# A change to a kernel

A Trainium2 kernel in Tile for eight cores. Each change is traced through the code before it is run; then its result is given, and at the end why.

## The inputs

From the reference program:

~~~python
D_MODEL = 2048
BATCH = 1
SEQ = 1024
DEPTH = 1
D_MIX = D_MODEL
CONV_K = 4
S5_WIDTH = D_MIX // 4
S5_GROUP = 16
S5_NGROUPS = S5_WIDTH // S5_GROUP
S5_STATE = 64
S5_DT_MIN = 1e-3
S5_DT_MAX = 1e-1
ML_HEADS = 4
ML_DV = 192
ML_DQK = ML_DV // 2
ML_WIDTH = ML_HEADS * ML_DV
ML_QK_DIM = ML_HEADS * ML_DQK
ML_CHUNK = 64
SSD_WIDTH = D_MIX - S5_WIDTH - ML_WIDTH
SSD_HEADDIM = 64
SSD_HEADS = SSD_WIDTH // SSD_HEADDIM
SSD_GROUPS = 4
SSD_RATIO = SSD_HEADS // SSD_GROUPS
SSD_STATE = 128
SSD_CHUNK = 128
SSD_CONV_DIM = SSD_WIDTH + 2 * SSD_GROUPS * SSD_STATE
SSD_DT_MIN = 1e-3
SSD_DT_MAX = 1e-1
IN_SIZES = (S5_WIDTH, S5_WIDTH,
            2 * ML_QK_DIM, ML_WIDTH,
            ML_HEADS, ML_HEADS, ML_WIDTH,
            ML_WIDTH,
            SSD_CONV_DIM, SSD_HEADS, SSD_WIDTH)
N_IN = sum(IN_SIZES)
DEEPNORM_ALPHA = (2.0 * DEPTH) ** 0.25
DEEPNORM_BETA = (8.0 * DEPTH) ** -0.25
EPS = 1e-5
kernel_name = 'hybrid_s5_mlstm_ssd_parallel_heads'
~~~

The reference program's inputs, by name, type and shape, before any split over the cores:

~~~text
x: bfloat16 [1, 1024, 2048]
w_in: bfloat16 [1, 2048, 6676]
w_out: bfloat16 [1, 2048, 2048]
ln_g: bfloat16 [1, 2048]
ln_b: bfloat16 [1, 2048]
s5_lambda_re: bfloat16 [1, 32, 64]
s5_lambda_im: bfloat16 [1, 32, 64]
s5_log_step: bfloat16 [1, 32]
s5_b_re: bfloat16 [1, 32, 64, 16]
s5_b_im: bfloat16 [1, 32, 64, 16]
s5_c_re: bfloat16 [1, 32, 16, 64]
s5_c_im: bfloat16 [1, 32, 16, 64]
s5_d: bfloat16 [1, 512]
s5_w_glu: bfloat16 [1, 512, 512]
s5_b_glu: bfloat16 [1, 512]
ml_conv_w: bfloat16 [1, 4, 768]
ml_conv_b: bfloat16 [1, 768]
ml_i_bias: bfloat16 [1, 4]
ml_f_bias: bfloat16 [1, 4]
ml_norm_g: bfloat16 [1, 768]
ssd_conv_w: bfloat16 [1, 4, 1792]
ssd_conv_b: bfloat16 [1, 1792]
ssd_dt_bias: bfloat16 [1, 12]
ssd_a_log: bfloat16 [1, 12]
ssd_d: bfloat16 [1, 12]
ssd_norm_g: bfloat16 [1, 768]
~~~

## The kernel

This version passes the check below. Parts that the changes do not touch are left out, as marked.

~~~python
import numpy as np
import concourse.bass as bass
from concourse import mybir
from concourse.libnrt import (PhysicalAddress, get_dma_mask_from_physical, logical_to_physical_core_id)
from concourse.kernels.custom_comms.subchip_allgather import plan as pair_plan
from concourse.kernels.custom_comms.operand import DstId, remote_transfer
A = mybir.ActivationFunctionType
OP = mybir.AluOpType
BF = mybir.dt.bfloat16
F32 = mybir.dt.float32
RG = [list(range(8))]
D = 2048
T = 1024
ALPHA = 2.0 ** 0.25
EPS = 1e-5
C_U, C_ZS5, C_Q, C_K, C_V = 0, 512, 1024, 1408, 1792
C_I, C_F, C_O, C_Z = 2560, 2564, 2568, 3336
C_X, C_B, C_C, C_DT, C_ZS = 4104, 4872, 5384, 5896, 5908
HT = 512
NH = 2
BIG = 1.0e30
MAGIC = 12582912.0
TWO_PI = 6.283185
def input_shard_spec():
    return {}
def kernel(tc, ins, outs):
# ... lines 27 to 29 left out
    half = pid % 2
    V, S, P, G, SY = nc.vector, nc.scalar, nc.tensor, nc.gpsimd, nc.sync
    ds = bass.ds
# ... lines 33 to 44 left out
    with ExitStack() as es:
        es.enter_context(nc.allow_non_contiguous_dma(reason="parameter columns"))
        es.enter_context(nc.allow_low_precision(reason="bf16 activations"))
        cp = es.enter_context(tc.tile_pool(name="cp", bufs=1))
        ep_cm = tc.tile_pool(name="ep", bufs=1, side="right")
        ep = ep_cm.__enter__()
        st = ep
        dr = es.enter_context(tc.tile_pool(name="dr", bufs=2, space=bass.MemoryType.DRAM))
        psA = es.enter_context(tc.tile_pool(name="psA", bufs=3, space=bass.MemoryType.PSUM))
        psS = es.enter_context(tc.tile_pool(name="psS", bufs=1, space=bass.MemoryType.PSUM))
        psB = es.enter_context(tc.tile_pool(name="psB", bufs=4, space=bass.MemoryType.PSUM))
        def bank(dt=F32, n=512):
            return psB.tile([128, n], dt, name="pb", tag="pb")
        xt = [cp.tile([128, 8, T], BF, name="xt%d" % i) for i in range(2)]
        def xk(k, a, b):
            return xt[k // 8][:, k % 8, a:b]
        cst = cp.tile([128, 512], F32, name="cst")
        S.dma_start(out=cst[:], in_=cdram[:])
        wBC = ep.tile([128, 16, 128], BF, name="wBC")
        wQK = ep.tile([128, 16, 96], BF, name="wQK")
        wX = ep.tile([128, 16, 103], BF, name="wX")
        wU = ep.tile([128, 16, 128], BF, name="wU")
        wT = cp.tile([128, 16, 384], BF, name="wT")
        def wload(eng, t, o, n, col, k0=0, k1=16):
            eng.dma_start(out=t[:, k0:k1, o:o + n], in_=wr[:, k0:k1, ds(col, n)])
        def xload(eng, k):
            eng.dma_start_transpose(out=xt[k // 8][:, k % 8:k % 8 + 1, :], in_=x[:, k * 128:(k + 1) * 128])
# ... lines 72 to 88 left out
        NI = 17
        iot = st.tile([128, NI], F32, name="iot")
        G.iota(iot[:, 0:8], pattern=[[-1, 8]], base=7, channel_multiplier=0, allow_small_or_imprecise_dtypes=True)
        G.iota(iot[:, 8:17], pattern=[[1, 9]], base=0, channel_multiplier=0, allow_small_or_imprecise_dtypes=True)
        iok = st.tile([128, 129], F32, name="iok")
        G.iota(iok[:], pattern=[[1, 129]], base=0, channel_multiplier=0, allow_small_or_imprecise_dtypes=True)
        identf, trif, negm, onesf = cst[:, 0:128], cst[:, 128:256], cst[:, 256:384], cst[:, 384:512]
        identb = cp.tile([128, 128], BF, name="identb")
        V.tensor_copy(out=identb[:], in_=identf)
        NPAR = 64
        pbs, pars = [], []
        for i in range(4):
            pbi = st.tile([128, NPAR], BF, name="pb16%d" % i)
            V.memset(pbi[:], 0.0)
            pbs.append(pbi)
            pars.append(cp.tile([128, NPAR], F32, name="par%d" % i))
        def sect(c):
            return 0 if c < 25 else (1 if c < 34 else (2 if c < 40 else 3))
        def cload(p0, n, col, ap, eng=None):
            (eng or G).dma_start(out=pbs[sect(col)][p0:p0 + n, col:col + ap.shape[-1]], in_=ap)
        def conv_load(p0, n, col, wname, bname, c0):
            cload(p0, n, col, ins[wname][0][:, ds(c0, n)].rearrange("k c -> c k"))
        PLR, PLI, PST, PSD, PBG, PGM, PGS = 34, 36, 38, 40, 44, 48, 54
# ... lines 112 to 119 left out
        sB = st.tile([128, 2, 2, 16], BF, name="sB")
        for ri, nm in ((0, "s5_b_re"), (1, "s5_b_im")):
            G.dma_start(out=sB[:, ri], in_=ins[nm][0][ds(pid * 4, 4)].rearrange("(a g) p c -> (g p) a c", a=2))
        sC = st.tile([64, 2, 2, 64], BF, name="sC")
# ... lines 124 to 127 left out
        PQ, PK, PX, PB, PC = 0, 5, 10, 15, 20
        convb = {"Q": [(0, 96, "ml_conv_b", half * 384 + head * 96)],
                 "X": [(0, 64, "ssd_conv_b", ssd_main), (64, 96, "ssd_conv_b", ssd_shr)]}
        browB = ep.tile([1, 128], BF, name="browB")
        G.dma_start(out=browB[:], in_=ins["ssd_conv_b"][:, ds(half * 512 + head * 128 + 768, 128)])
        browQ = {}
        for nm, n in (("Q", 96), ("X", 96)):
            dg = ep.tile([128, 4, n], BF, name="dg" + nm)
# ... lines 136 to 142 left out
        conv_load(64, 32, PX, "ssd_conv_w", "ssd_conv_b", ssd_shr)
        def bload(col, ap):
            n = ap.shape[-1]
            G.dma_start(out=pbs[sect(col)][:, col:col + n], in_=ap.partition_broadcast(128))
        PI, PA, PD, PS = 25, 29, 31, 33
# ... lines 148 to 158 left out
        def pc(c, n=1, p=128):
            return pars[sect(c)][0:p, c:c + n]
        V.tensor_copy(out=pars[2][:], in_=pbs[2][:])
        V.tensor_scalar(out=pars[0][:, 0:25], in0=pbs[0][:, 0:25], scalar1=0.5, scalar2=None, op0=OP.mult)
        step = st.tile([128, 2], F32, name="step")
        S.activation(out=step[:], in_=pc(PST, 2), func=A.Exp)
        sre = st.tile([128, 2], F32, name="sre")
        V.tensor_mul(out=sre[:], in0=pc(PLR, 2), in1=step[:])
        sim = st.tile([128, 2], F32, name="sim")
        V.tensor_mul(out=sim[:], in0=pc(PLI, 2), in1=step[:])
        def frac(out, in_, off=0.0):
            t = st.tile(list(in_.shape), F32, name="frt", tag="frt%d" % (in_.free_size()))
            if off:
                V.tensor_scalar(out=out, in0=in_, scalar1=off, scalar2=None, op0=OP.add)
                in_ = out
            V.tensor_scalar(out=t[:], in0=in_, scalar1=MAGIC, scalar2=MAGIC, op0=OP.add, op1=OP.subtract)
            V.tensor_tensor(out=out, in0=in_, in1=t[:], op=OP.subtract)
        turn = st.tile([128, 2], F32, name="turn")
        V.tensor_scalar(out=turn[:], in0=sim[:], scalar1=float(1.0 / (2 * np.pi)), scalar2=None, op0=OP.mult)
        frac(turn[:], turn[:])
        ang = st.tile([128, 2, NI], F32, name="ang")
        V.tensor_tensor(out=ang[:], in0=iot[:].unsqueeze(1).to_broadcast([128, 2, NI]),
                        in1=turn[:].unsqueeze(2).to_broadcast([128, 2, NI]), op=OP.mult)
        frac(ang[:], ang[:])
        mag = st.tile([128, 2, NI], F32, name="mag")
        V.tensor_tensor(out=mag[:], in0=iot[:].unsqueeze(1).to_broadcast([128, 2, NI]),
                        in1=sre[:].unsqueeze(2).to_broadcast([128, 2, NI]), op=OP.mult)
        S.activation(out=mag[:], in_=mag[:], func=A.Exp)
        r8 = cp.tile([128, 2], F32, name="r8")
        S.activation(out=r8[:], in_=sre[:], func=A.Exp, scale=8.0)
        t8 = st.tile([128, 2], F32, name="t8")
        V.tensor_scalar(out=t8[:], in0=turn[:], scalar1=8.0, scalar2=None, op0=OP.mult)
        frac(t8[:], t8[:])
        angk = st.tile([128, 2, 129], F32, name="angk")
        V.tensor_tensor(out=angk[:], in0=iok[:].unsqueeze(1).to_broadcast([128, 2, 129]),
                        in1=t8[:].unsqueeze(2).to_broadcast([128, 2, 129]), op=OP.mult)
        frac(angk[:], angk[:])
        angc = st.tile([128, 2, NI], F32, name="angc")
        frac(angc[:], ang[:], 0.25)
        angkc = st.tile([128, 2, 129], F32, name="angkc")
        frac(angkc[:], angk[:], 0.25)
        pw = st.tile([128, 2, 2, NI], F32, name="pw")
        S.activation(out=pw[:, 0], in_=angc[:], func=A.Sin, scale=TWO_PI)
        S.activation(out=pw[:, 1], in_=ang[:], func=A.Sin, scale=TWO_PI)
        cosk = cp.tile([128, 2, 129], F32, name="cosk")
        S.activation(out=cosk[:], in_=angkc[:], func=A.Sin, scale=TWO_PI)
        sink = cp.tile([128, 2, 3, 129], F32, name="sink")
        last_sin = S.activation(out=sink[:, :, 0], in_=angk[:], func=A.Sin, scale=TWO_PI)
        V.tensor_scalar(out=sink[:, :, 1], in0=sink[:, :, 0], scalar1=-1.0, scalar2=None, op0=OP.mult)
# ... lines 208 to 210 left out
        q1 = st.tile([128, 8, 2], F32, name="q1")
        lr, li = pc(PLR, 2), pc(PLI, 2)
        V.tensor_scalar(out=q1[:, 0], in0=pw[:, 0, :, 9], scalar1=-1.0, scalar2=None, op0=OP.add)
        lbi = pw[:, 1, :, 9]
        V.tensor_mul(out=q1[:, 1], in0=lr, in1=lr)
        V.tensor_mul(out=q1[:, 2], in0=li, in1=li)
        V.tensor_add(out=q1[:, 1], in0=q1[:, 1], in1=q1[:, 2])
        V.reciprocal(out=q1[:, 1], in_=q1[:, 1])
        V.tensor_mul(out=q1[:, 2], in0=q1[:, 0], in1=lr)
        V.tensor_mul(out=q1[:, 3], in0=lbi, in1=li)
        V.tensor_add(out=q1[:, 2], in0=q1[:, 2], in1=q1[:, 3])
        V.tensor_mul(out=q1[:, 2], in0=q1[:, 2], in1=q1[:, 1])
        V.tensor_mul(out=q1[:, 3], in0=lbi, in1=lr)
        V.tensor_mul(out=q1[:, 4], in0=q1[:, 0], in1=li)
        V.tensor_sub(out=q1[:, 3], in0=q1[:, 3], in1=q1[:, 4])
        V.tensor_mul(out=q1[:, 3], in0=q1[:, 3], in1=q1[:, 1])
        qr = q1[:, 2].unsqueeze(2).to_broadcast([128, 2, 16])
        qi = q1[:, 3].unsqueeze(2).to_broadcast([128, 2, 16])
        bb = st.tile([128, 2, 2, 16], F32, name="bb")
        bt = st.tile([128, 2, 16], F32, name="bt")
        V.tensor_mul(out=bb[:, 0], in0=sB[:, 0], in1=qr)
        V.tensor_mul(out=bt[:], in0=sB[:, 1], in1=qi)
        V.tensor_sub(out=bb[:, 0], in0=bb[:, 0], in1=bt[:])
        bt2 = st.tile([128, 2, 16], F32, name="bt2")
        V.tensor_mul(out=bb[:, 1], in0=sB[:, 0], in1=qi)
        V.tensor_mul(out=bt2[:], in0=sB[:, 1], in1=qr)
        V.tensor_add(out=bb[:, 1], in0=bb[:, 1], in1=bt2[:])
        cT = st.tile([128, 2, 2, 16], F32, name="cT")
# ... lines 239 to 245 left out
        Bp = st.tile([128, 2, 2, 240], BF, name="Bp")
        V.memset(Bp[:], 0.0)
        CPz = st.tile([128, 2, 2, 256], BF, name="CPz")
# ... lines 249 to 251 left out
        VT = st.tile([128, 2, 2, 128], BF, name="VT")
        ta = st.tile([128, 9, 16], F32, name="ta")
        tb = st.tile([128, 9, 16], F32, name="tb")
        for pr in range(2):
            def pwb(ri, lo, n):
                return pw[:, ri, pr, lo:lo + n].unsqueeze(2).to_broadcast([128, n, 16])
            def mb(t, ri, n):
                return t[:, ri, pr].unsqueeze(1).to_broadcast([128, n, 16])
# ... lines 260 to 273 left out
        CPO = cp.tile([128, 2, 4, 128], BF, name="CPO")
# ... lines 275 to 278 left out
        Vs = cp.tile([128, 2, 2, 128], BF, name="Vs")
# ... lines 280 to 284 left out
        Tg = cp.tile([128, 4, 128], BF, name="Tg")
        hd = st.tile([128, 4], F32, name="hd")
        V.tensor_scalar(out=hd[:], in0=pbs[3][:, PSD:PSD + 4], scalar1=0.5, scalar2=None, op0=OP.mult)
# ... lines 288 to 297 left out
        Mext = cp.tile([128, 1 + T], F32, name="Mext")
        V.memset(Mext[:, 0:1], 0.0)
        Fc = cp.tile([128, 9], F32, name="Fc")
        V.memset(Fc[:, 0:1], 0.0)
        zcol = cp.tile([128, 1], F32, name="zcol")
        V.memset(zcol[:], 0.0)
        wO = cp.tile([128, 16, 1024], BF, name="wO")
        wG = cp.tile([128, 4, 512], BF, name="wG")
        wor = ins["w_out"][0].rearrange("(k p) n -> p k n", p=128)
        def proj_ch(wt, m, h, pool=None):
            ps = psA.tile([128, HT], F32, name="pa", tag="pa") if pool is None else pool.tile([128, HT], F32, name="s5p", tag="s5p")
            for k in range(16):
                P.matmul(out=ps[0:m, :], lhsT=wt[:, k, 0:m], rhs=xk(k, h * HT, (h + 1) * HT),
                         start=(k == 0), stop=(k == 15))
            return ps
        def pair_gather(cx, i, dst, src):
            for arm in tc.SwitchCoreId([mybir.EngineType.Pool], n=128):
                me = pair_plan(2, 0)[arm.pa.phys]
                trs = []
                for w in me.writes:
                    pa = PhysicalAddress.from_phys(w.dst)
                    trs.append(remote_transfer(dst_ids=[DstId(rid=pa.rid, pnc=pa.pnc)], dma_engine_mask=w.engines,
                                               remote_sem=cx.sems[i].sem, src=src[:], dst=dst[:, me.rank]))
                cx.remote_dma_fused(trs)
            cx.wait_inc(cx.sems[i], 16, acquire=[dst[:]])
        cin, dgs = {}, {}
        onesb = ep.tile([1, HT], BF, name="onesb")
        V.memset(onesb[:], 1.0)
        V.tensor_scalar(out=browB[:], in0=browB[:], scalar1=0.5, scalar2=None, op0=OP.mult)
        for nm, n, pcol in (("B", 128, PB), ("Q", 96, PQ), ("X", 96, PX)):
            kk_ = n if n == 128 else n + 1
            t = ep.tile([128, 3 + T], BF, name="cin" + nm)
            V.memset(t[:, 0:3], 0.0)
            dg = browQ[nm] if n < 128 else ep.tile([128, 4, n], BF, name="dg" + nm)
# ... lines 332 to 338 left out
        def conv_silu(nm, ps, pcol, h, out):
            t, n, kk_ = cin[nm]
            o = h * HT
            with tc.issue_after(last_sin.ins):
                S.activation(out=t[0:n, 3 + o:3 + o + HT], in_=ps[0:n, :], func=A.Copy)
            pcv = bank()
            for kk in range(4):
                ke = kk_ if kk == 3 else n
                P.matmul(out=pcv[0:n, :], lhsT=dgs[nm][0:ke, kk], rhs=t[0:ke, o + kk:o + kk + HT], start=(kk == 0),
                         stop=(kk == 3 and n < 128))
            if n == 128:
                P.matmul(out=pcv[:], lhsT=browB[:], rhs=onesb[:], start=False, stop=True)
            th = ep.tile([128, HT], BF, name="th", tag="th", bufs=2)
            S.activation(out=th[0:n, :], in_=pcv[0:n, :], func=A.Tanh)
            V.scalar_tensor_tensor(out=out, in0=th[0:n, :], scalar=1.0, in1=pcv[0:n, :], op0=OP.add, op1=OP.mult)
        pr2 = [cp.tile([128, 2, T], BF, name="pr2%d" % h) for h in range(2)]
        xs_ = []
        for h in range(NH):
            xsnd = ep.tile([128, T], BF, name="xsnd%d" % h)
# ... lines 358 to 363 left out
        with tc.collective(replica_groups=RG, shared_outs=[pr2[0][:], pr2[1][:]], sems=3) as cx:
            passed = cx.remote_sem_update_broadcast(cx.sems[2]).ins
            for h in range(NH):
                if h:
                    conv_silu("B", psb[h], PB, h, xs_[h][:, 0:HT])
                conv_silu("Q", psq[h], PQ, h, xs_[h][0:96, HT:T])
                pair_gather(cx, h, pr2[h], xs_[h])
            cx.wait_inc(cx.sems[2], passed.remote_sem_inc(), acquire_for_writing=[pr2[0][:]])
        G.tensor_copy(out=wG[0:1, 0, 0:1], in_=pr2[1][0:1, 0, 0:1])
        SY.dma_start(out=wG[:], in_=ins["s5_w_glu"][0].rearrange("(k p) n -> p k n", p=128))
        for kk in range(8):
            G.tensor_copy(out=wO[0:1, 2 * kk, 0:1], in_=pr2[1][0:1, 0, 0:1])
            SY.dma_start(out=wO[:, 2 * kk:2 * kk + 2], in_=wor[:, 2 * kk:2 * kk + 2, ds(half * 1024, 1024)])
        Bc = [pr2[h][:, 0, 0:HT] for h in range(2)]
        Cc = [pr2[h][:, 1, 0:HT] for h in range(2)]
        qc = [pr2[h][0:96, 0, HT:T] for h in range(2)]
        kc = [pr2[h][0:96, 1, HT:T] for h in range(2)]
        xc = cp.tile([128, T], BF, name="xc")
        gt = cp.tile([128, 8, 4], F32, name="gt")
        for h in range(NH):
            psx = proj_ch(wX, 103, h)
            grow = ep.tile([7, HT], F32, name="grow", tag="y2")
            S.activation(out=grow[:], in_=psx[96:103, :], func=A.Copy)
            conv_silu("X", psx, PX, h, xc[0:96, h * HT:(h + 1) * HT])
            pgt = bank(F32, 28)
            for c in range(4):
                P.transpose(out=pgt[:, 7 * c:7 * c + 7], in_=grow[:, c * 128:(c + 1) * 128], identity=identf[0:7, 0:7])
            pgv = pgt[:].rearrange("p (c g) -> p c g", c=4)
            gts = gt[:, 4 * h:4 * h + 4]
            V.tensor_copy(out=gts[:, :, 0:1], in_=pgv[:, :, 0:1])
            V.tensor_scalar(out=gts[:, :, 1:2], in0=pgv[:, :, 4:5], scalar1=-1.0, scalar2=None, op0=OP.mult)
            V.tensor_copy(out=gts[:, :, 2:3], in_=pgv[:, :, ds(half + 5, 1)])
            V.tensor_copy(out=gts[:, :, 3:4], in_=pgv[:, :, ds((half + 1) % 2 + 5, 1)])
        V.tensor_copy(out=pars[1][:], in_=pbs[1][:])
        gsgn = cp.tile([128, 4], F32, name="gsgn")
        V.memset(gsgn[:], 1.0)
        V.memset(gsgn[:, 1:2], -1.0)
        gbias = cp.tile([128, 4], F32, name="gbias")
        V.tensor_mul(out=gbias[:], in0=pc(PI, 4), in1=gsgn[:])
        gcoef = cp.tile([128, 3], F32, name="gcoef")
        V.memset(gcoef[:], -1.0)
        aexp = st.tile([128, 2], F32, name="aexp")
        S.activation(out=aexp[:], in_=pc(PA, 2), func=A.Exp)
        V.tensor_scalar(out=gcoef[:, 1:3], in0=aexp[:], scalar1=-1.0, scalar2=None, op0=OP.mult)
        V.tensor_add(out=gt[:], in0=gt[:], in1=gbias[:].unsqueeze(1).to_broadcast([128, 8, 4]))
        ga = ep.tile([128, 8, 3], F32, name="ga")
        S.activation(out=ga[:], in_=gt[:, :, 1:4], func=A.Abs)
        S.activation(out=ga[:], in_=ga[:], func=A.Exp, scale=-1.0)
        S.activation(out=ga[:], in_=ga[:], func=A.Ln, bias=1.0)
        sp = cp.tile([128, 8, 3], F32, name="sp")
        V.scalar_tensor_tensor(out=sp[:], in0=gt[:, :, 1:4], scalar=0.0, in1=ga[:], op0=OP.max, op1=OP.add)
        vals = ep.tile([128, 8, 3], F32, name="vals")
        V.tensor_mul(out=vals[:], in0=sp[:], in1=gcoef[:].unsqueeze(1).to_broadcast([128, 8, 3]))
        pg = bank(F32, 48)
        vf = vals[:].rearrange("p a b -> p (a b)")
        P.matmul(out=pg[:, 0:24], lhsT=trif, rhs=vf, start=True, stop=True)
        P.matmul(out=pg[:, 24:48], lhsT=onesf, rhs=vf, start=True, stop=True)
        cum = cp.tile([128, 16, 3], F32, name="cum")
        V.tensor_copy(out=cum[:].rearrange("p a b -> p (a b)"), in_=pg[:])
        cw, tot = cum[:, 0:8], cum[:, 8:16]
        V.tensor_tensor_scan(out=Fc[:, 1:9], data0=tot[:, :, 0], data1=zcol[:].to_broadcast([128, 8]), initial=0.0,
                             op0=OP.add, op1=OP.add)
        Ft = cp.tile([128, 8], F32, name="Ft")
        V.tensor_add(out=Ft[:], in0=cw[:, :, 0], in1=Fc[:, 0:8])
        bj = cp.tile([128, 8], F32, name="bj")
        V.tensor_sub(out=bj[:], in0=gt[:, :, 0], in1=Ft[:])
        SC = float(96 ** -0.5)
        lnsc = cp.tile([128, 1], F32, name="lnsc")
        V.memset(lnsc[:], float(np.log(96 ** -0.5)))
        Dm, Ct, qt = [], [], []
        diagD = cp.tile([96, 96], BF, name="diagD")
        V.tensor_scalar(out=diagD[:, 0:64], in0=identf[0:96, 0:64], scalar1=pc(PD, 1, 96), scalar2=None, op0=OP.mult)
        V.tensor_scalar(out=diagD[:, 64:96], in0=identf[0:96, 64:96], scalar1=pc(PD + 1, 1, 96), scalar2=None, op0=OP.mult)
        ex = cp.tile([128, 8, 8], F32, name="ex")
        sc3 = cp.tile([128, 8, 2, 3], F32, name="sc3")
        V.tensor_copy(out=sc3[:, :, 0, 0:2], in_=sp[:, :, 1:2].to_broadcast([128, 8, 2]))
        V.tensor_copy(out=sc3[:, :, 0, 2:3], in_=sp[:, :, 2:3])
        def dmats(h):
            c0 = 4 * h
            pbb = bank()
            pam = bank()
            pas = bank()
            for c in range(4):
                P.transpose(out=pbb[:, c * 128:(c + 1) * 128], in_=bj[:, c0 + c:c0 + c + 1].to_broadcast([128, 128]), identity=identf)
                P.transpose(out=pam[:, c * 128:(c + 1) * 128], in_=cw[:, c0 + c, 1:2].to_broadcast([128, 128]), identity=identf)
                P.transpose(out=pas[:, c * 128:(c + 1) * 128], in_=cw[:, c0 + c, 2:3].to_broadcast([128, 128]), identity=identf)
            Ms = Mext[:, 1 + h * HT:1 + (h + 1) * HT]
            V.tensor_tensor_scan(out=Ms, data0=pbb[:], data1=zcol[:].to_broadcast([128, HT]),
                                 initial=Mext[:, h * HT:h * HT + 1], op0=OP.max, op1=OP.max)
            D_ = cp.tile([128, 3, 4, 128], BF, name="Dm%d" % h)
            for e_, (src, col, sc_) in enumerate(((Ms, bj, -1.0), (pam[:], cw[:, :, 1], 1.0), (pas[:], cw[:, :, 2], 1.0))):
                Em = cp.tile([128, 4, 128], F32, name="Em", tag="Em", bufs=2)
                for c in range(4):
                    V.scalar_tensor_tensor(out=Em[:, c], in0=src[:, c * 128:(c + 1) * 128], scalar=col[:, c0 + c:c0 + c + 1],
                                           in1=negm, op0=OP.subtract, op1=(OP.subtract if e_ == 0 else OP.add))
                S.activation(out=D_[:, e_], in_=Em[:], func=A.Exp, scale=sc_, **({} if e_ else {"bias": lnsc[:, 0:1]}))
            Dm.append(D_)
            C_ = cp.tile([128, 2, HT], BF, name="Ct%d" % h)
            S.activation(out=C_[:, 0], in_=pam[:], func=A.Exp)
            S.activation(out=C_[:, 1], in_=pas[:], func=A.Exp)
            V.tensor_mul(out=C_[:], in0=C_[:], in1=Cc[h].unsqueeze(1).to_broadcast([128, 2, HT]))
            Ct.append(C_)
            q_ = cp.tile([96, HT], BF, name="qt%d" % h)
            for c in range(4):
                S.activation(out=q_[:, c * 128:(c + 1) * 128], in_=Ms[0:96, c * 128:(c + 1) * 128], func=A.Exp, scale=-1.0,
                             bias=Mext[0:96, (c0 + c) * 128:(c0 + c) * 128 + 1])
            V.scalar_tensor_tensor(out=q_[:], in0=qc[h], scalar=SC, in1=q_[:], op0=OP.mult, op1=OP.mult)
            qt.append(q_)
            pm = bank(F32, 4)
            for c in range(4):
                P.matmul(out=pm[:, c:c + 1], lhsT=Ms[:, c * 128:(c + 1) * 128], rhs=identf[:, 0:1], start=True, stop=True)
            V.scalar_tensor_tensor(out=ex[:, 7, c0:c0 + 4], in0=pm[:], scalar=-1.0, in1=Ft[:, c0:c0 + 4], op0=OP.mult, op1=OP.subtract)
            Mse = Mext[:, h * HT:h * HT + HT].rearrange("p (c t) -> p c t", t=128)[:, :, 0]
            Mee = Mext[:, 1 + h * HT:1 + h * HT + HT].rearrange("p (c t) -> p c t", t=128)[:, :, 127]
            V.tensor_sub(out=ex[:, 0, c0:c0 + 4], in0=bj[:, c0:c0 + 4], in1=Mee)
            V.tensor_sub(out=ex[:, 1, c0:c0 + 4], in0=Mse, in1=Mee)
            V.tensor_sub(out=ex[:, 2:4, c0:c0 + 4], in0=tot[:, c0:c0 + 4, 1].unsqueeze(1).to_broadcast([128, 2, 4]), in1=cw[:, c0:c0 + 4, 1].unsqueeze(1).to_broadcast([128, 2, 4]))
            V.tensor_sub(out=ex[:, 4, c0:c0 + 4], in0=tot[:, c0:c0 + 4, 2], in1=cw[:, c0:c0 + 4, 2])
            V.tensor_copy(out=ex[:, 5:7, c0:c0 + 4], in_=tot[:, c0:c0 + 4, 1:3].rearrange("p c b -> p b c"))
            S.activation(out=ex[:, 0:8, c0:c0 + 4], in_=ex[:, 0:8, c0:c0 + 4], func=A.Exp)
            V.tensor_mul(out=sc3[:, c0:c0 + 4, 1], in0=sc3[:, c0:c0 + 4, 0], in1=ex[:, 2:5, c0:c0 + 4].rearrange("p b c -> p c b"))
        def s5core():
            wsc = ep.tile([128, 2, 2, 129], F32, name="wsc")
            V.memset(wsc[:, :, :, 0:1], 0.0)
            pv = psS.tile([128, 512], F32, name="s5p", tag="s5p")
            for pr in range(2):
                for ri in range(2):
                    for g2 in range(2):
                        P.matmul(out=pv[64 * g2:64 * g2 + 64, (pr * 2 + ri) * 128:(pr * 2 + ri + 1) * 128],
                                 lhsT=Vs[:, ri, pr, 64 * g2:64 * g2 + 64], rhs=U[:, 2 * pr + g2, :], start=True, stop=True)
            pvv = pv[:].rearrange("p (a r k) -> p a r k", a=2, r=2)
            m1 = ep.tile([128, 2, 2, 128], F32, name="m1", tag="m1")
            m2 = ep.tile([128, 2, 2, 128], F32, name="m2", tag="m2")
            V.tensor_mul(out=m1[:], in0=pvv, in1=cosk[:, :, 1:129].unsqueeze(2).to_broadcast([128, 2, 2, 128]))
            for ri in range(2):
                V.tensor_mul(out=m2[:, :, ri], in0=pvv[:, :, 1 - ri], in1=sink[:, :, ri, 1:129])
            V.tensor_add(out=m1[:], in0=m1[:], in1=m2[:])
            for pr in range(2):
                for ri in range(2):
                    V.tensor_tensor_scan(out=wsc[:, pr, ri, 1:129], data0=r8[:, pr:pr + 1].to_broadcast([128, 128]),
                                         data1=m1[:, pr, ri], initial=wsc[:, pr, ri, 0:1], op0=OP.mult, op1=OP.add)
            n1 = ep.tile([128, 2, 2, 128], F32, name="n1", tag="m1")
            n2 = ep.tile([128, 2, 2, 128], F32, name="n2", tag="m2")
            wv = wsc[:, :, :, 0:128]
            V.tensor_mul(out=n1[:], in0=wv, in1=cosk[:, :, 0:128].unsqueeze(2).to_broadcast([128, 2, 2, 128]))
            for ri in range(2):
                V.tensor_mul(out=n2[:, :, ri], in0=wv[:, :, 1 - ri], in1=sink[:, :, 1 + ri, 0:128])
            sst = ep.tile([128, 2, 2, 128], BF, name="sst")
            V.tensor_add(out=sst[:], in0=n1[:], in1=n2[:])
            py = psS.tile([128, 512], F32, name="s5p", tag="s5p")
            for g in range(4):
                o_ = py[:, g * 128:(g + 1) * 128]
                P.matmul(out=o_, lhsT=Tg[:, g], rhs=U[:, g, :], start=True, stop=False)
                for ri in range(2):
                    P.matmul(out=o_, lhsT=CPO[:, ri, g], rhs=sst[:, g // 2, ri, :], start=False, stop=(ri == 1))
            y2 = ep.tile([128, 512], F32, name="y2", tag="y2")
            S.activation(out=y2[:], in_=py[:], func=A.Square)
            V.tensor_scalar(out=y2[:], in0=y2[:], scalar1=0.17886, scalar2=1.0, op0=OP.mult, op1=OP.add)
            V.tensor_mul(out=y2[:], in0=y2[:], in1=py[:])
            S.activation(out=y2[:], in_=y2[:], func=A.Tanh, scale=1.5957691216057308)
            gy = ep.tile([128, 512], BF, name="gy")
            V.scalar_tensor_tensor(out=gy[:], in0=y2[:], scalar=1.0, in1=py[:], op0=OP.add, op1=OP.mult)
            gd = dr.tile([8, 16, 4, 128], BF, name="gd", tag="gd")
            SY.dma_start(out=gd[:].rearrange("i c g k -> (i c) g k"), in_=gy[:].rearrange("p (g k) -> p g k", g=4))
            gT = ep.tile([64, 8, 128], BF, name="gT")
            for g in range(4):
                SY.dma_start(out=gT[16 * g:16 * g + 16], in_=gd[:, :, g, :].rearrange("i c k -> c i k"))
            for h in range(NH):
                gv = gT[:, :, h * 64:(h + 1) * 64].rearrange("p i (c k) -> p c k i", c=4)
                for two in range(2):
                    S.activation(out=snd5[0:64, :, two, h].rearrange("p c (k i) -> p c k i", i=8), in_=gv, func=A.Copy)
        rcv0 = cp.tile([128, 8, 196], BF, name="rcv0")
        Cst, Cstb, Sst, Sstb = {}, {}, {}, {}
        snd = [cp.tile([128, 4, 2, 196], BF, name="snd%d" % h) for h in range(2)]
        vzg = {}
        def tproj(h):
            c0 = 4 * h
            v1 = cp.tile([128, 4, 97], BF, name="v1", tag="v1", bufs=2)
            G.memset(v1[:, :, 96:97], 1.0)
            zg = cp.tile([128, 4, 192], BF, name="zg", tag="zg", bufs=2)
            Gm = cp.tile([128, 4, 96], BF, name="Gm", tag="Gm", bufs=2)
            for c in range(4):
                pt = psA.tile([128, HT], F32, name="pa", tag="pa")
                t0 = (c0 + c) * 128
                for k in range(16):
                    P.matmul(out=pt[:, 0:384], lhsT=xk(k, t0, t0 + 128), rhs=wT[:, k, :], start=(k == 0), stop=(k == 15))
                tht = cp.tile([128, 288], BF, name="tht", tag="tht", bufs=2)
                S.activation(out=v1[:, c, 0:96], in_=pt[:, 0:96], func=A.Copy)
                S.activation(out=tht[:], in_=pt[:, 96:384], func=A.Tanh, scale=0.5)
                V.scalar_tensor_tensor(out=zg[:, c], in0=tht[:, 96:288], scalar=1.0, in1=pt[:, 192:384],
                                       op0=OP.add, op1=OP.mult)
                V.scalar_tensor_tensor(out=Gm[:, c], in0=tht[:, 0:96], scalar=1.0, in1=zg[:, c, 0:96], op0=OP.add, op1=OP.mult)
            vzg[h] = (v1, zg, Gm)
        def chunks(h, anchor=None):
            ssq4 = cp.tile([128, 4, 2], F32, name="ssq4", tag="ssq4", bufs=2)
            for c in range(4):
                if anchor is not None and c > 0:
                    with tc.issue_after(anchor.ins):
                        chunk(h, c, ssq4)
                else:
                    chunk(h, c, ssq4)
            for two in range(2):
                V.tensor_copy(out=snd[h][:, :, two, 192:194], in_=ssq4[:])
                V.tensor_tensor(out=snd[h][:, :, two, 194:196], in0=ssq4[:], in1=snd[h][:, :, two, 192:194], op=OP.subtract)
        def chunk(h, c, ssq4):
            c0 = 4 * h
            v1, zg, Gm = vzg[h]
            if True:
# ... lines 572 to 578 left out
                Btm = cp.tile([128, 128], BF, name="Btm", tag="Btm", bufs=2)
                S.activation(out=Btm[:], in_=pt[:, 0:128], func=A.Copy)
                ktm = cp.tile([128, 96], BF, name="ktm", tag="ktm", bufs=2)
                S.activation(out=ktm[:], in_=pt[:, 128:224], func=A.Copy, scale=ex[:, 0, cc:cc + 1])
                x3 = cp.tile([128, 2, 96], BF, name="x3", tag="x3", bufs=2)
# ... lines 584 to 590 left out
                Pd = cp.tile([128, 3, 128], BF, name="Pd", tag="Pd", bufs=2)
# ... lines 592 to 604 left out
                rd = cp.tile([128, 2], F32, name="rd", tag="rd", bufs=2)
# ... lines 606 to 611 left out
                junk = cp.tile([128, 96], BF, name="junk", tag="junk", bufs=2)
                S.activation(out=junk[:], in_=ph[:, 0:96], func=A.Square, scale=rd[:, 1:2], accum_out=ssq4[:, c, 0:1])
                junk2 = cp.tile([128, 96], BF, name="junk2", tag="junk2", bufs=2)
                S.activation(out=junk2[:], in_=ysd, func=A.Square, accum_out=ssq4[:, c, 1:2])
                if cc < 7:
                    Cst[cc + 1] = cp.tile([96, 97], F32, name="Cst", tag="Cst", bufs=2)
                    Sst[cc + 1] = cp.tile([128, 96], F32, name="Sst", tag="Sst", bufs=2)
                    Cstb[cc + 1] = cp.tile([96, 97], BF, name="Cstb", tag="Cstb", bufs=2)
                    Sstb[cc + 1] = cp.tile([128, 96], BF, name="Sstb", tag="Sstb", bufs=2)
                    pst = bank(F32, 256)
                    P.matmul(out=pst[:, 0:96], lhsT=Btm[:], rhs=x3[:, 1], start=True, stop=True)
                    P.matmul(out=pst[0:96, 128:225], lhsT=ktm[:], rhs=v1[:, c], start=True, stop=True)
                    if cc == 0:
                        V.tensor_copy(out=Sst[1][:], in_=pst[:, 0:96])
                        V.tensor_copy(out=Cst[1][:], in_=pst[0:96, 128:225])
                    else:
                        for hh, sl in ((0, slice(0, 64)), (1, slice(64, 96))):
                            V.scalar_tensor_tensor(out=Sst[cc + 1][:, sl], in0=Sst[cc][:, sl], scalar=ex[:, 5 + hh, cc:cc + 1],
                                                   in1=pst[:, sl], op0=OP.mult, op1=OP.add)
                        V.scalar_tensor_tensor(out=Cst[cc + 1][:], in0=Cst[cc][:], scalar=ex[0:96, 1, cc:cc + 1],
                                               in1=pst[0:96, 128:225], op0=OP.mult, op1=OP.add)
                    S.activation(out=Sstb[cc + 1][:], in_=Sst[cc + 1][:], func=A.Copy)
                    S.activation(out=Cstb[cc + 1][:], in_=Cst[cc + 1][:], func=A.Copy)
        dmats(0)
        snd5 = cp.tile([128, 4, 2, 2, 128], BF, name="snd5")
        upm = ep.tile([64, 8, 128], BF, name="upm", tag="m2")
        thz = ep.tile([128, T], BF, name="thz", tag="m1")
        for h in range(NH):
            psu = proj_ch(wU, 128, h)
            S.activation(out=upm[:, :, h * 64:(h + 1) * 64], in_=psu[0:64, :].rearrange("p (k j) -> p j k", j=8), func=A.Copy)
            S.activation(out=thz[64:128, h * HT:(h + 1) * HT], in_=psu[64:128, :], func=A.Tanh, scale=0.5)
            zv = thz[64:128, h * HT:(h + 1) * HT]
            V.scalar_tensor_tensor(out=zv, in0=zv, scalar=1.0, in1=psu[64:128, :], op0=OP.add, op1=OP.mult)
            G.tensor_scalar(out=snd5[64:128, :, :, h], in0=zv.rearrange("p (c t) -> p c t", c=4).unsqueeze(2).to_broadcast([64, 4, 2, 128]), scalar1=0.25, scalar2=None, op0=OP.mult)
        ud = dr.tile([8, 16, 4, 128], BF, name="ud", tag="ud")
        for g in range(4):
            SY.dma_start(out=ud[:, :, g, :].rearrange("j c k -> c j k"), in_=upm[16 * g:16 * g + 16])
        U = ep.tile([128, 4, 128], BF, name="U")
        SY.dma_start(out=U[:], in_=ud[:].rearrange("j c g k -> (j c) g k"))
        tproj(0)
        for t_, c_, n_, nm_ in ((pbs[3], PBG, 4, "s5_b_glu"), (pbs[3], PGM, 6, "ml_norm_g"), (pbs[3], PGS, 6, "ssd_norm_g")):
            SY.dma_start(out=t_[:, c_:c_ + n_], in_=ins[nm_][0].rearrange("(m p) -> p m", p=128))
        chunks(0)
        with tc.collective(replica_groups=RG, shared_outs=[rcv0[:]], sems=1) as c0_:
# ... lines 656 to 658 left out
        s5core()
        dmats(1)
        tproj(1)
        ep_cm.__exit__(None, None, None)
        lt = es.enter_context(tc.tile_pool(name="lt", bufs=1, side="right", reuse_waits="tile"))
        rcv = [rcv0, lt.tile([128, 8, 196], BF, name="rcv1")]
        rcv5 = lt.tile([128, 8, 256], BF, name="rcv5")
        mvr = [lt.tile([128, 8, 2], F32, name="mvr%d" % h) for h in range(2)]
        mix5 = lt.tile([128, 4, 2, 128], BF, name="mix5")
        lng = lt.tile([128, 1024], BF, name="lng")
        lnb = lt.tile([128, 1024], BF, name="lnb")
        xres = [lt.tile([128, 1024], BF, name="xres%d" % h) for h in range(2)]
        def rsqrt(x_, n):
            y = lt.tile([128, n], F32, name="rsy", tag="rsy%d" % n, bufs=2)
            t_ = lt.tile([128, n], F32, name="rst", tag="rst%d" % n, bufs=2)
            I32 = mybir.dt.int32
            V.tensor_scalar(out=t_[:].bitcast(I32), in0=x_.bitcast(I32), scalar1=1, scalar2=None, op0=OP.arith_shift_right)
            V.tensor_scalar(out=y[:].bitcast(I32), in0=t_[:].bitcast(I32), scalar1=-1.0, scalar2=1597463007.0, op0=OP.mult, op1=OP.add)
            for it in range(3):
                V.scalar_tensor_tensor(out=t_[:], in0=x_, scalar=-0.5, in1=y[:], op0=OP.mult, op1=OP.mult)
                V.tensor_mul(out=t_[:], in0=t_[:], in1=y[:])
                V.scalar_tensor_tensor(out=(x_ if it == 2 else y[:]), in0=t_[:], scalar=1.5, in1=y[:], op0=OP.add, op1=OP.mult)
        def to_first(sem, dst, src):
            for arm in tc.SwitchCoreId([mybir.EngineType.Pool], n=512):
                rank = arm.logical % 8
                first = arm.logical - rank
                def phys(r):
                    return logical_to_physical_core_id(first + r, arm.node_id_4)
                pa = PhysicalAddress.from_phys(phys(0))
                masks = [get_dma_mask_from_physical(phys(r), phys(0)) for r in range(8)]
                cx.remote_dma(dst[:, rank], src, remote_sem=sem, pid=pa.pnc, routing_id=pa.rid, dma_engine_mask=masks[rank])
                if rank == 0:
                    cx.wait_inc(sem, sum(bin(m).count("1") for m in masks), acquire=[dst])
        def exchange5():
            n5 = cx.remote_dma_broadcast_einops(rcv5[:], snd5[:].rearrange("p c b h f -> p (c b) (h f)"), remote_sem=cx.sems[2],
                                                rearrange="R p S f -> S p R f")
            cx.wait_inc(cx.sems[2], n5, acquire=[rcv5[:]])
        def glu():
            gpk = lt.tile([128, 4, 256], BF, name="gpk")
            zpk = lt.tile([128, 4, 256], BF, name="zpk")
# ... lines 699 to 703 left out
            for m in range(4):
# ... lines 705 to 707 left out
                tg = lt.tile([128, 256], BF, name="tg", tag="tg", bufs=2)
                S.activation(out=tg[:], in_=pt[:], func=A.Tanh, scale=0.5, bias=bgh[:, m:m + 1])
                V.scalar_tensor_tensor(out=mix5[:, m].rearrange("p h t -> p (h t)"), in0=tg[:], scalar=1.0, in1=zpk[:, m], op0=OP.add, op1=OP.mult)
        def exchange(h):
            n1_ = cx.remote_dma_broadcast_einops(rcv[h][:], snd[h][:].rearrange("p c b f -> p (c b) f"), remote_sem=cx.sems[h],
                                                 rearrange="R p S f -> S p R f")
            cx.wait_inc(cx.sems[h], n1_, acquire=[rcv[h][:]])
        mixs = {}
        anchors = {}
        def front(h):
            mix = lt.tile([128, 12, 128], BF, name="mix", tag="mix", bufs=2)
            ssv = lt.tile([128, 8, 2], F32, name="ssv", tag="ssv")
            rc = rcv[h]
            V.tensor_add(out=ssv[:], in0=rc[:, :, 192:194], in1=rc[:, :, 194:196])
            nr = lt.tile([128, 8], F32, name="nr", tag="nr")
# ... lines 723 to 728 left out
            mn = lt.tile([128, 12, 128], BF, name="mn", tag="mn")
# ... lines 730 to 737 left out
            for q in range(3):
                pt = bank(BF, 512) if h else psA.tile([128, 512], BF, name="pa", tag="pa")
# ... lines 740 to 749 left out
        def back_ml(h):
            mix = mixs[h]
            po = [psA.tile([128, 512], F32, name="pa", tag="pa") for _ in range(2)]
            pos[h] = po
            for k in range(4, 16):
                for n in range(2):
                    P.matmul(out=po[n][:], lhsT=mix[:, k - 4], rhs=wO[:, k, n * 512:(n + 1) * 512], start=(k == 4), stop=False)
        def back(h):
# ... lines 758 to 761 left out
            res = lt.tile([128, 1024], F32, name="res", tag="res")
            bst = lt.tile([128, 2, 6], F32, name="bst", tag="bst")
# ... lines 764 to 767 left out
            mv = lt.tile([128, 2], F32, name="mv%d" % h)
# ... lines 769 to 771 left out
            st4 = lt.tile([128, 8], F32, name="st4", tag="st4")
# ... lines 773 to 781 left out
            nb = lt.tile([128, 2, 512], BF, name="nb%d" % h)
            nm = lt.tile([128, 2, 512], BF, name="nm", tag="nm")
# ... lines 784 to 800 left out
        V.tensor_copy(out=pars[3][:], in_=pbs[3][:])
        V.tensor_scalar(out=pars[3][:, PGM:PGM + 6], in0=pars[3][:, PGM:PGM + 6], scalar1=0.25, scalar2=None, op0=OP.mult)
        bgh = cp.tile([128, 4], F32, name="bgh")
        V.tensor_scalar(out=bgh[:], in0=pc(PBG, 4), scalar1=0.5, scalar2=None, op0=OP.mult)
# ... lines 805 to 821 left out
~~~

## The check

Each version is built for the chip and then run in the instruction-level simulator with its race detector on. The run must end, and the outputs must be finite and agree with the reference within bounds. A version can fail by a data race, a semaphore race, a deadlock, NaN or inf, wrong values, a read of memory that it has not written, or a refusal by the build. The simulator fills memory that was never written with NaN and refuses most reads of bytes that still belong to an earlier tile. Tile gives a tile its slot at its first write; tiles of one tag take their slots in the order in which the code first writes them, while other ready work may be reordered; a deadlock over slots is found when the kernel is built.

## Change 1, to the kernel above

~~~diff
--- before.py
+++ after.py
@@ -380,20 +380,6 @@
         kc = [pr2[h][0:96, 1, HT:T] for h in range(2)]
         xc = cp.tile([128, T], BF, name="xc")
         gt = cp.tile([128, 8, 4], F32, name="gt")
-        for h in range(NH):
-            psx = proj_ch(wX, 103, h)
-            grow = ep.tile([7, HT], F32, name="grow", tag="y2")
-            S.activation(out=grow[:], in_=psx[96:103, :], func=A.Copy)
-            conv_silu("X", psx, PX, h, xc[0:96, h * HT:(h + 1) * HT])
-            pgt = bank(F32, 28)
-            for c in range(4):
-                P.transpose(out=pgt[:, 7 * c:7 * c + 7], in_=grow[:, c * 128:(c + 1) * 128], identity=identf[0:7, 0:7])
-            pgv = pgt[:].rearrange("p (c g) -> p c g", c=4)
-            gts = gt[:, 4 * h:4 * h + 4]
-            V.tensor_copy(out=gts[:, :, 0:1], in_=pgv[:, :, 0:1])
-            V.tensor_scalar(out=gts[:, :, 1:2], in0=pgv[:, :, 4:5], scalar1=-1.0, scalar2=None, op0=OP.mult)
-            V.tensor_copy(out=gts[:, :, 2:3], in_=pgv[:, :, ds(half + 5, 1)])
-            V.tensor_copy(out=gts[:, :, 3:4], in_=pgv[:, :, ds((half + 1) % 2 + 5, 1)])
         V.tensor_copy(out=pars[1][:], in_=pbs[1][:])
         gsgn = cp.tile([128, 4], F32, name="gsgn")
         V.memset(gsgn[:], 1.0)
@@ -405,28 +391,49 @@
         aexp = st.tile([128, 2], F32, name="aexp")
         S.activation(out=aexp[:], in_=pc(PA, 2), func=A.Exp)
         V.tensor_scalar(out=gcoef[:, 1:3], in0=aexp[:], scalar1=-1.0, scalar2=None, op0=OP.mult)
-        V.tensor_add(out=gt[:], in0=gt[:], in1=gbias[:].unsqueeze(1).to_broadcast([128, 8, 4]))
-        ga = ep.tile([128, 8, 3], F32, name="ga")
-        S.activation(out=ga[:], in_=gt[:, :, 1:4], func=A.Abs)
-        S.activation(out=ga[:], in_=ga[:], func=A.Exp, scale=-1.0)
-        S.activation(out=ga[:], in_=ga[:], func=A.Ln, bias=1.0)
         sp = cp.tile([128, 8, 3], F32, name="sp")
-        V.scalar_tensor_tensor(out=sp[:], in0=gt[:, :, 1:4], scalar=0.0, in1=ga[:], op0=OP.max, op1=OP.add)
-        vals = ep.tile([128, 8, 3], F32, name="vals")
-        V.tensor_mul(out=vals[:], in0=sp[:], in1=gcoef[:].unsqueeze(1).to_broadcast([128, 8, 3]))
-        pg = bank(F32, 48)
-        vf = vals[:].rearrange("p a b -> p (a b)")
-        P.matmul(out=pg[:, 0:24], lhsT=trif, rhs=vf, start=True, stop=True)
-        P.matmul(out=pg[:, 24:48], lhsT=onesf, rhs=vf, start=True, stop=True)
         cum = cp.tile([128, 16, 3], F32, name="cum")
-        V.tensor_copy(out=cum[:].rearrange("p a b -> p (a b)"), in_=pg[:])
+        ncw = cp.tile([128, 8, 3], F32, name="ncw")
         cw, tot = cum[:, 0:8], cum[:, 8:16]
-        V.tensor_tensor_scan(out=Fc[:, 1:9], data0=tot[:, :, 0], data1=zcol[:].to_broadcast([128, 8]), initial=0.0,
-                             op0=OP.add, op1=OP.add)
         Ft = cp.tile([128, 8], F32, name="Ft")
-        V.tensor_add(out=Ft[:], in0=cw[:, :, 0], in1=Fc[:, 0:8])
         bj = cp.tile([128, 8], F32, name="bj")
-        V.tensor_sub(out=bj[:], in0=gt[:, :, 0], in1=Ft[:])
+        sc3 = cp.tile([128, 8, 2, 3], F32, name="sc3")
+        def xproj(h):
+            psx = proj_ch(wX, 103, h)
+            grow = ep.tile([7, HT], F32, name="grow", tag="y2")
+            S.activation(out=grow[:], in_=psx[96:103, :], func=A.Copy)
+            pgt = bank(F32, 28)
+            for c in range(4):
+                P.transpose(out=pgt[:, 7 * c:7 * c + 7], in_=grow[:, c * 128:(c + 1) * 128], identity=identf[0:7, 0:7])
+            pgv = pgt[:].rearrange("p (c g) -> p c g", c=4)
+            hc = slice(4 * h, 4 * h + 4)
+            gts = gt[:, hc]
+            V.tensor_copy(out=gts[:, :, 0:1], in_=pgv[:, :, 0:1])
+            V.tensor_scalar(out=gts[:, :, 1:2], in0=pgv[:, :, 4:5], scalar1=-1.0, scalar2=None, op0=OP.mult)
+            V.tensor_copy(out=gts[:, :, 2:3], in_=pgv[:, :, ds(half + 5, 1)])
+            V.tensor_copy(out=gts[:, :, 3:4], in_=pgv[:, :, ds((half + 1) % 2 + 5, 1)])
+            V.tensor_add(out=gts, in0=gts, in1=gbias[:].unsqueeze(1).to_broadcast([128, 4, 4]))
+            ga = ep.tile([128, 4, 3], F32, name="ga", tag="ga", bufs=2)
+            S.activation(out=ga[:], in_=gts[:, :, 1:4], func=A.Abs)
+            S.activation(out=ga[:], in_=ga[:], func=A.Exp, scale=-1.0)
+            S.activation(out=ga[:], in_=ga[:], func=A.Ln, bias=1.0)
+            V.scalar_tensor_tensor(out=sp[:, hc], in0=gts[:, :, 1:4], scalar=0.0, in1=ga[:], op0=OP.max, op1=OP.add)
+            vals = ep.tile([128, 4, 3], F32, name="vals", tag="vals", bufs=2)
+            V.tensor_mul(out=vals[:], in0=sp[:, hc], in1=gcoef[:].unsqueeze(1).to_broadcast([128, 4, 3]))
+            pg = bank(F32, 24)
+            vf = vals[:].rearrange("p a b -> p (a b)")
+            P.matmul(out=pg[:, 0:12], lhsT=trif, rhs=vf, start=True, stop=True)
+            P.matmul(out=pg[:, 12:24], lhsT=onesf, rhs=vf, start=True, stop=True)
+            V.tensor_copy(out=cum[:].rearrange("p (two a) b -> p two (a b)", two=2)[:, :, 12 * h:12 * h + 12],
+                          in_=pg[:].rearrange("p (two f) -> p two f", two=2))
+            V.tensor_tensor_scan(out=Fc[:, 1 + 4 * h:5 + 4 * h], data0=tot[:, hc, 0], data1=zcol[:].to_broadcast([128, 4]),
+                                 initial=Fc[:, 4 * h:4 * h + 1], op0=OP.add, op1=OP.add)
+            V.tensor_add(out=Ft[:, hc], in0=cw[:, hc, 0], in1=Fc[:, 4 * h:4 * h + 4])
+            V.tensor_sub(out=bj[:, hc], in0=gt[:, hc, 0], in1=Ft[:, hc])
+            V.tensor_scalar(out=ncw[:, hc], in0=cw[:, hc], scalar1=-1.0, scalar2=None, op0=OP.mult)
+            V.tensor_copy(out=sc3[:, hc, 0, 0:2], in_=sp[:, hc, 1:2].to_broadcast([128, 4, 2]))
+            V.tensor_copy(out=sc3[:, hc, 0, 2:3], in_=sp[:, hc, 2:3])
+            conv_silu("X", psx, PX, h, xc[0:96, h * HT:(h + 1) * HT])
         SC = float(96 ** -0.5)
         lnsc = cp.tile([128, 1], F32, name="lnsc")
         V.memset(lnsc[:], float(np.log(96 ** -0.5)))
@@ -435,9 +442,8 @@
         V.tensor_scalar(out=diagD[:, 0:64], in0=identf[0:96, 0:64], scalar1=pc(PD, 1, 96), scalar2=None, op0=OP.mult)
         V.tensor_scalar(out=diagD[:, 64:96], in0=identf[0:96, 64:96], scalar1=pc(PD + 1, 1, 96), scalar2=None, op0=OP.mult)
         ex = cp.tile([128, 8, 8], F32, name="ex")
-        sc3 = cp.tile([128, 8, 2, 3], F32, name="sc3")
-        V.tensor_copy(out=sc3[:, :, 0, 0:2], in_=sp[:, :, 1:2].to_broadcast([128, 8, 2]))
-        V.tensor_copy(out=sc3[:, :, 0, 2:3], in_=sp[:, :, 2:3])
+        negb = cp.tile([128, 128], BF, name="negb")
+        V.tensor_copy(out=negb[:], in_=negm)
         def dmats(h):
             c0 = 4 * h
             pbb = bank()
@@ -445,22 +451,25 @@
             pas = bank()
             for c in range(4):
                 P.transpose(out=pbb[:, c * 128:(c + 1) * 128], in_=bj[:, c0 + c:c0 + c + 1].to_broadcast([128, 128]), identity=identf)
-                P.transpose(out=pam[:, c * 128:(c + 1) * 128], in_=cw[:, c0 + c, 1:2].to_broadcast([128, 128]), identity=identf)
-                P.transpose(out=pas[:, c * 128:(c + 1) * 128], in_=cw[:, c0 + c, 2:3].to_broadcast([128, 128]), identity=identf)
+                P.matmul(out=pam[:, c * 128:(c + 1) * 128], lhsT=cw[:, c0 + c, 1:2].to_broadcast([128, 128]), rhs=identf, start=(c == 0), stop=True, skip_group_check=True)
+                P.matmul(out=pas[:, c * 128:(c + 1) * 128], lhsT=cw[:, c0 + c, 2:3].to_broadcast([128, 128]), rhs=identf, start=(c == 0), stop=True, skip_group_check=True)
             Ms = Mext[:, 1 + h * HT:1 + (h + 1) * HT]
             V.tensor_tensor_scan(out=Ms, data0=pbb[:], data1=zcol[:].to_broadcast([128, HT]),
                                  initial=Mext[:, h * HT:h * HT + 1], op0=OP.max, op1=OP.max)
             D_ = cp.tile([128, 3, 4, 128], BF, name="Dm%d" % h)
-            for e_, (src, col, sc_) in enumerate(((Ms, bj, -1.0), (pam[:], cw[:, :, 1], 1.0), (pas[:], cw[:, :, 2], 1.0))):
-                Em = cp.tile([128, 4, 128], F32, name="Em", tag="Em", bufs=2)
-                for c in range(4):
-                    V.scalar_tensor_tensor(out=Em[:, c], in0=src[:, c * 128:(c + 1) * 128], scalar=col[:, c0 + c:c0 + c + 1],
-                                           in1=negm, op0=OP.subtract, op1=(OP.subtract if e_ == 0 else OP.add))
-                S.activation(out=D_[:, e_], in_=Em[:], func=A.Exp, scale=sc_, **({} if e_ else {"bias": lnsc[:, 0:1]}))
+            Em = cp.tile([128, 4, 128], F32, name="Em", tag="Em")
+            for c in range(4):
+                V.scalar_tensor_tensor(out=Em[:, c], in0=Ms[:, c * 128:(c + 1) * 128], scalar=bj[:, c0 + c:c0 + c + 1],
+                                       in1=negm, op0=OP.subtract, op1=OP.subtract)
+            S.activation(out=D_[:, 0], in_=Em[:], func=A.Exp, scale=-1.0, bias=lnsc[:, 0:1])
             Dm.append(D_)
             C_ = cp.tile([128, 2, HT], BF, name="Ct%d" % h)
-            S.activation(out=C_[:, 0], in_=pam[:], func=A.Exp)
-            S.activation(out=C_[:, 1], in_=pas[:], func=A.Exp)
+            for e_, pa_ in ((1, pam), (2, pas)):
+                S.activation(out=C_[:, e_ - 1], in_=pa_[:], func=A.Exp)
+                for c in range(4):
+                    P.matmul(out=pa_[:, c * 128:(c + 1) * 128], lhsT=identb[:], rhs=negb[:], start=False, stop=True, skip_group_check=True)
+                for c in range(4):
+                    S.activation(out=D_[:, e_, c], in_=pa_[:, c * 128:(c + 1) * 128], func=A.Exp, bias=ncw[:, c0 + c, e_:e_ + 1])
             V.tensor_mul(out=C_[:], in0=C_[:], in1=Cc[h].unsqueeze(1).to_broadcast([128, 2, HT]))
             Ct.append(C_)
             q_ = cp.tile([96, HT], BF, name="qt%d" % h)
@@ -632,7 +641,9 @@
                                                in1=pst[0:96, 128:225], op0=OP.mult, op1=OP.add)
                     S.activation(out=Sstb[cc + 1][:], in_=Sst[cc + 1][:], func=A.Copy)
                     S.activation(out=Cstb[cc + 1][:], in_=Cst[cc + 1][:], func=A.Copy)
+        xproj(0)
         dmats(0)
+        xproj(1)
         snd5 = cp.tile([128, 4, 2, 2, 128], BF, name="snd5")
         upm = ep.tile([64, 8, 128], BF, name="upm", tag="m2")
         thz = ep.tile([128, T], BF, name="thz", tag="m1")
@@ -648,6 +659,8 @@
             SY.dma_start(out=ud[:, :, g, :].rearrange("j c k -> c j k"), in_=upm[16 * g:16 * g + 16])
         U = ep.tile([128, 4, 128], BF, name="U")
         SY.dma_start(out=U[:], in_=ud[:].rearrange("j c g k -> (j c) g k"))
+        dmats(1)
+        s5core()
         tproj(0)
         for t_, c_, n_, nm_ in ((pbs[3], PBG, 4, "s5_b_glu"), (pbs[3], PGM, 6, "ml_norm_g"), (pbs[3], PGS, 6, "ssd_norm_g")):
             SY.dma_start(out=t_[:, c_:c_ + n_], in_=ins[nm_][0].rearrange("(m p) -> p m", p=128))
@@ -656,8 +669,6 @@
             n0_ = c0_.remote_dma_broadcast_einops(rcv0[:], snd[0][:].rearrange("p c b f -> p (c b) f"), remote_sem=c0_.sems[0],
                                                   rearrange="R p S f -> S p R f")
             c0_.wait_inc(c0_.sems[0], n0_, acquire=[rcv0[:]])
-        s5core()
-        dmats(1)
         tproj(1)
         ep_cm.__exit__(None, None, None)
         lt = es.enter_context(tc.tile_pool(name="lt", bufs=1, side="right", reuse_waits="tile"))
@@ -674,10 +685,10 @@
             I32 = mybir.dt.int32
             V.tensor_scalar(out=t_[:].bitcast(I32), in0=x_.bitcast(I32), scalar1=1, scalar2=None, op0=OP.arith_shift_right)
             V.tensor_scalar(out=y[:].bitcast(I32), in0=t_[:].bitcast(I32), scalar1=-1.0, scalar2=1597463007.0, op0=OP.mult, op1=OP.add)
-            for it in range(3):
+            for it in range(2):
                 V.scalar_tensor_tensor(out=t_[:], in0=x_, scalar=-0.5, in1=y[:], op0=OP.mult, op1=OP.mult)
                 V.tensor_mul(out=t_[:], in0=t_[:], in1=y[:])
-                V.scalar_tensor_tensor(out=(x_ if it == 2 else y[:]), in0=t_[:], scalar=1.5, in1=y[:], op0=OP.add, op1=OP.mult)
+                V.scalar_tensor_tensor(out=(x_ if it == 1 else y[:]), in0=t_[:], scalar=1.5, in1=y[:], op0=OP.add, op1=OP.mult)
         def to_first(sem, dst, src):
             for arm in tc.SwitchCoreId([mybir.EngineType.Pool], n=512):
                 rank = arm.logical % 8
~~~

### Trace

**Step 1. Hunks in order.**
- H1 removes the inline X loop: `psx` (psA "pa"), `grow` (tag "y2"), `pgt` (psB "pb"), `gt`, `xc`.
- H2 removes whole-tensor gate math and adds `ncw` [128,8,3] and `xproj(h)`. It touches `gt`, `sp`, `cum`, `Fc`, `Ft`, `bj`, `sc3`, `ga`/`vals` (bufs=2) and `pg` [128,24].
- H3 drops the late `sc3` and adds `negb` BF [128,128].
- H4 changes `dmats`: `pam`/`pas` by matmul, `Em` with one buffer, the mask added in PSUM, `D_[:, 1:3]` by exp with bias `ncw`.
- H5 calls `xproj(0)`, `dmats(0)`, `xproj(1)`.
- H6 and H7 move `dmats(1)` and `s5core()` ahead of `tproj(0)`.
- H8 cuts `rsqrt` from three to two iterations.

**Step 2. Names and first writers after the move.** `xproj` reads `gbias`, `gcoef`, `trif`, `onesf`, `zcol` and `Fc[:, 0:1]`. `V.tensor_copy(out=pars[1][:], ...)`, `gbias` and `gcoef` are written above the definition, and it is called only after them. `Fc[:, 0:1]` and `zcol` have memsets. The convolution takes weights from `dgs`, so moving the `pars[1]` copy ahead leaves it alone. `snd5` is created before `s5core()` is called, and so is `U`. No name lacks a writer.

**Step 3. Slices of the gates, both trips.**
h=0: `hc` = 0:4; `pg[:, 0:12]` holds in-chunk sums and `pg[:, 12:24]` totals. The destination `cum` viewed as (2, 24) takes columns 0:12 of each half. Half 0 is `cw` rows 0..3 times 3, half 1 is `tot` rows 0..3.
h=1: columns 12:24, so rows 4..7 of each. All 48 values are covered after both.
The scan: h=0 writes `Fc[:, 1:5]` from `Fc[:, 0:1]` = 0; h=1 writes `Fc[:, 5:9]` from `Fc[:, 4:5]`, the last value of h=0. The running total matches the single scan of eight. `Ft` uses `Fc[:, 0:4]`, then `Fc[:, 4:8]`.
The two `start=True` matmuls into `pg` are each complete alone. The second clears bits, not data, so columns 0:12 keep their values.

**Step 4. Does `dmats(0)` read anything of half 1 before `xproj(1)`?** Its reads of the gate tensors and of `Mext` are `bj[:, c0 + c]`, `cw[:, c0 + c]`, `tot[:, c0:c0 + 4]`, `Ft[:, c0:c0 + 4]`, `sc3[:, c0:c0 + 4, 0]`, `ncw[:, c0 + c]`, and `Mext` columns 0..512. With c0=0 all lie in chunks 0..3, the gate slices written by `xproj(0)` and `Mext` columns 1..512 by the scan in `dmats(0)` itself; `Mext[:, 0:1]` has a memset. `dmats(1)` starts its scan at `Mext[:, 512:513]`, written by `dmats(0)`. Covered.

**Step 5. Written-bits in `pam` and `pas`.** Each is [128,512] F32, one full 2 KiB bank. c=0 has `start=True`: the Trainium skill's PSUM page says this clears the bits of the whole bank over the written quadrants, all four here. Columns 0:128 are written and their bits set. c=1, 2, 3 have `start=False` on clear bits, so they overwrite and set. If an fp32 matmul runs in several passes, later passes find the bits set and add, which is wanted. Stale bits from the slot's earlier user are gone after c=0.
The value: out[m,n] = sum over t of cw[t]·ident[t,n] = cw[n], the same as the old transpose.
Then `lhsT=identb[:], rhs=negb[:], start=False` on set bits adds negm[m,n] for each of four blocks. Nothing else writes that bank in between, since two live tiles do not share one.

**Step 6. Is the mask still right, or does NaN arise?** The old form was (pam − cw[p]) + negm, then exp. The new form is exp((pam + negm) − cw[p]) through `ncw`. The lines that build `cdram` are left out; `BIG = 1.0e30` indicates a finite mask, and bf16 holds that magnitude. Zero times a finite number is zero, so the identity product does not make NaN. Masked entries give exp(≈ −1e30) = 0; unmasked entries get exactly 0 added. `ncw[:, c0 + c, e_:e_ + 1]` with e_ = 1, 2 matches the old `cw[:, :, 1]`, `cw[:, :, 2]`. `ncw` is written in `xproj` for `hc`. Old e_ = 0 keeps its sign, scale −1 and `lnsc` bias. Values agree.

**Step 7. Could `Ct` see the masked PSUM?** `S.activation(out=C_[:, e_ - 1], in_=pa_[:], func=A.Exp)` precedes the adding matmuls in the code. The PE write after an ACT read, and the ACT read after the PE write, are dependencies on one tile, for which Tile places semaphores. The same tracking keeps ACT and PE off the bank together.

**Step 8. Slots.** psB has four "pb" slots. First writes run `pgt`, `pg`, `pcv`, `pbb`, `pam`, `pas`, `pm`. `pm` can reuse the slot of `pcv`, which needs the convolution's ACT and V reads; these wait on nothing later. `pam` and `pas` are held until the D exps, whose inputs do not wait on `pm`. In `xproj(1)` `pgt` follows `pbb`'s release by the scan. psA has three: `psx` is held until the `conv_silu` copy at the end of `xproj`, which waits on nothing later. No cycle.
`Em` with one slot: four V writes, one exp, then `dmats(1)` refills after that exp.

**Step 9. Tags across the moved `s5core`.** "y2": `grow`, `grow`, `y2`, as before in order. "m2": `upm`, `m2`, `n2`; `upm` is freed by the `ud` stores. "m1": `thz`, `m1`, `n1`; `thz` is freed by the `snd5` tensor_scalar. `U` loads from `ud` before the `pv` matmuls. The "s5p" slot passes `pv` to `py` after `m2` reads `pvv`. In the code, `gd` and `gT` now come before the three parameter loads into `pbs[3]`, whose printed late consumer is the final `pars[3]` copy. Nothing `s5core` waits on comes from `tproj(0)` or the collective.

**Step 10. Space.** `Em` gives back 2048 bytes; `negb` takes 256 and `ncw` 96. `ga` and `vals` go from 96 bytes each to two of 48. Total use falls.

**Step 11. Operand rules.** The mask matmul has both inputs BF in SBUF and fp32 output. The broadcast `lhsT` is the operand the old transpose also fed as its stationary side. V instructions take at most one tensor from PSUM: the `cum` copy reads `pg` alone. GpSimd gains no PSUM operand. `skip_group_check=True` covers the split groups; the Trainium skill does not say more of it.

**Step 12. `rsqrt`.** At `it == 1` the result goes to `x_`, after both uses of `x_`. Starting from roughly 3.4e-2 error, one Newton step leaves about 1.8e-3 and a second about 5e-6. That is below bf16 rounding of the outputs.

**Step 13. Chunk.** `chunk` is partly left out. It takes `Dm`, `Ct`, `qt`, `ex` and `sc3`, whose shapes and values are unchanged.

**Step 14. Weighing.** No fault was found. The riskiest new access is the `start=False` mask add into `pam`/`pas`; it is closed by `start=(c == 0)` over a whole private bank, which leaves every bit set before the add. The remaining doubt is the handling of the split groups and the unseen mask constant. The forecast is a pass.

Verdict before the run: it passes the check (chance of passing: 86 in 100).

### Result

The version passed the check.

## Why change 1 passed

A near version produced NaN or inf:

~~~text
concourse.bass_interp.WorkerFailure: Worker process crashed during simulation: 1 (exit code 1)
Worker 1 raised bass_rust.NonfiniteError: dt.float32@pb_947_set:[[512, 128], [1, 128]]_acted has 1653 nonfinite elements, 10.089111328125%
~~~

From that version to this one:

~~~diff
--- before.py
+++ after.py
@@ -452,6 +452,6 @@
             for c in range(4):
                 P.transpose(out=pbb[:, c * 128:(c + 1) * 128], in_=bj[:, c0 + c:c0 + c + 1].to_broadcast([128, 128]), identity=identf)
-                P.transpose(out=pam[:, c * 128:(c + 1) * 128], in_=cw[:, c0 + c, 1:2].to_broadcast([128, 128]), identity=identf)
-                P.transpose(out=pas[:, c * 128:(c + 1) * 128], in_=cw[:, c0 + c, 2:3].to_broadcast([128, 128]), identity=identf)
+                P.matmul(out=pam[:, c * 128:(c + 1) * 128], lhsT=cw[:, c0 + c, 1:2].to_broadcast([128, 128]), rhs=identf, start=(c == 0), stop=True, skip_group_check=True)
+                P.matmul(out=pas[:, c * 128:(c + 1) * 128], lhsT=cw[:, c0 + c, 2:3].to_broadcast([128, 128]), rhs=identf, start=(c == 0), stop=True, skip_group_check=True)
             Ms = Mext[:, 1 + h * HT:1 + (h + 1) * HT]
             V.tensor_tensor_scan(out=Ms, data0=pbb[:], data1=zcol[:].to_broadcast([128, HT]),
~~~

The place most open to failure is the mask added in PSUM: `P.matmul(out=pa_[...], lhsT=identb[:], rhs=negb[:], start=False, ...)` must add to `cw`, not replace it. It adds only where the written-bits are set. The Trainium skill's PSUM page states the rule: a write with the first flag clears the bits, not the data, of the whole 2 KiB bank over its quadrants. `pam` and `pas` each fill one bank. `start=(c == 0)` clears once, and all four blocks then set their bits and keep them.

The near version filled the bank with four `P.transpose` calls. Its failure fits each one clearing the bank, which leaves bits set only on the last block, columns 384:512. Block 0 is then overwritten by the mask, and the exponential takes `negm` plus `ncw` alone: exp(−cw) wherever the mask is zero, with no `cw[n]` to cancel it.

The message agrees with this. Its tensor has row step 512 and 128 columns, so 16384 elements, of which 1653 is 10.089 %. 1653 = 57·58/2, a triangle of 57 rows, as an overflow on partitions 71 to 127 of a causal mask would give. Whether the bank was `pam` or `pas` is not named. That a transpose starts with the first flag is inferred from this run, not printed.

On a chip. No chip run of this version is shown, and a pass in the simulator leaves that open.

The trace in hindsight. The forecast was right. Step 5 decided it: it ran the bits through c=0 to 3 and found all of them set before the mask add. Step 6 supplied the other half, that `ncw` cancels against the kept `cw`.



Step 6 rested on the left-out `cdram` lines for a finite mask, and step 12's 3.4e-2 starting error was stated without derivation. Step 5's remark on several fp32 passes was a guess. The pass settles, for the simulator, the two doubts of step 14: it took the split groups with `skip_group_check=True`, and the mask constant made no NaN. Step 5 called the value the same as the old transpose's without noting that the transposes would have left other bits.

To carry over. When a change adds `start=False` matmuls onto every piece of a PSUM bank that several pieces on the same quadrants have already filled, check which pieces still have their written-bits set: each write that starts a group clears the bits of the whole bank over its quadrants, so only the first piece may start one.
